# A change to a kernel

A Trainium2 kernel in Tile for eight cores. Each change is traced through the code before it is run; then its result is given, and at the end why.

## The inputs

From the reference program:

~~~python
D_MODEL = 2048
BATCH = 1
SEQ = 256
DEPTH = 1
CHUNK = 64
Q_BLOCK = 128
EPS = 1e-6
DA_HEADS = 8
DA_HEAD_DIM = 128
DA_V_DIM = 2 * DA_HEAD_DIM
DA_WIDTH = DA_HEADS * DA_V_DIM
MLA_HEADS = 16
MLA_Q_RANK = 768
MLA_KV_RANK = 512
MLA_NOPE_DIM = 128
MLA_ROPE_DIM = 64
MLA_V_DIM = 128
MLA_QK_DIM = MLA_NOPE_DIM + MLA_ROPE_DIM
MLA_WIDTH = MLA_HEADS * MLA_V_DIM
ROPE_THETA = 10000.0
D_FF = 5632
IN_SPLITS = (
    DA_HEADS * 2 * DA_HEAD_DIM,
    DA_HEADS * 2 * DA_HEAD_DIM,
    DA_WIDTH,
    MLA_Q_RANK,
    MLA_KV_RANK,
    MLA_ROPE_DIM,
    D_MODEL,
    D_MODEL,
)
N_IN = sum(IN_SPLITS)
kernel_name = 'hybrid_diffattn_mla_macaron'
_drawn_inputs = setup_float32
def setup_float32(seed: int = 0) -> dict:
    key = jax.random.key(0)
    ks = list(jax.random.split(key, 32))
    f32 = jnp.float32
    def w(shape, fan_in):
        return jax.random.normal(ks.pop(), shape, f32) * fan_in ** -0.5
    def g(shape):
        return 1.0 + 0.02 * jax.random.normal(ks.pop(), shape, f32)
    def lam():
        return 0.1 * jax.random.normal(ks.pop(), (DEPTH, DA_HEAD_DIM), f32)
    L = DEPTH
    return {
        'x': jax.random.normal(ks.pop(), (BATCH, SEQ, D_MODEL), f32),
        'ffn1_norm_g': g((L, D_MODEL)),
        'ffn1_w1': w((L, D_MODEL, D_FF), D_MODEL),
        'ffn1_w3': w((L, D_MODEL, D_FF), D_MODEL),
        'ffn1_w2': w((L, D_FF, D_MODEL), D_FF),
        'mix_norm_g': g((L, D_MODEL)),
        'w_in': w((L, D_MODEL, N_IN), D_MODEL),
        'da_q_norm_g': g((L, DA_HEAD_DIM)),
        'da_k_norm_g': g((L, DA_HEAD_DIM)),
        'da_lambda_q1': lam(),
        'da_lambda_k1': lam(),
        'da_lambda_q2': lam(),
        'da_lambda_k2': lam(),
        'da_subln_g': g((L, DA_V_DIM)),
        'mla_q_a_norm_g': g((L, MLA_Q_RANK)),
        'mla_w_qb': w((L, MLA_Q_RANK, MLA_HEADS * MLA_QK_DIM), MLA_Q_RANK),
        'mla_kv_a_norm_g': g((L, MLA_KV_RANK)),
        'mla_w_kvb': w((L, MLA_KV_RANK, MLA_HEADS * (MLA_NOPE_DIM + MLA_V_DIM)), MLA_KV_RANK),
        'mla_q_norm_g': g((L, MLA_QK_DIM)),
        'mla_k_norm_g': g((L, MLA_QK_DIM)),
        'w_branch_a': w((L, DA_WIDTH, D_MODEL), DA_WIDTH),
        'w_branch_b': w((L, MLA_WIDTH, D_MODEL), MLA_WIDTH),
        'w_out': w((L, D_MODEL, D_MODEL), D_MODEL),
        'ffn2_norm_g': g((L, D_MODEL)),
        'ffn2_w1': w((L, D_MODEL, D_FF), D_MODEL),
        'ffn2_w3': w((L, D_MODEL, D_FF), D_MODEL),
        'ffn2_w2': w((L, D_FF, D_MODEL), D_FF),
    }
def setup_float32(seed=0):
    import zlib
    import numpy as np
    out = dict(_drawn_inputs(seed))
    spreads = {}
    factors = {'ffn1_norm_g': 5.754,
     'mix_norm_g': 4.235,
     'da_q_norm_g': 8.0,
     'da_k_norm_g': 7.201,
     'da_subln_g': 7.251,
     'mla_q_a_norm_g': 8.0,
     'mla_kv_a_norm_g': 8.0,
     'mla_q_norm_g': 8.0,
     'mla_k_norm_g': 8.0,
     'ffn2_norm_g': 7.78}
    for name, (base, spread) in spreads.items():
        noise = np.random.default_rng([zlib.crc32(name.encode()), seed]).standard_normal(out[name].shape)
        drawn = base * np.exp(spread * noise) if base else spread * noise
        out[name] = __import__('jax').numpy.asarray(drawn.astype(out[name].dtype))
    for name, factor in factors.items():
        out[name] = (out[name] * factor).astype(out[name].dtype)
    return out
def setup_inputs():
    return {k: jnp.asarray(v).astype(jnp.bfloat16) for k, v in setup_float32(0).items()}
~~~

## The kernel

This version passes the check below. Parts that the changes do not touch are left out, as marked.

~~~python
from contextlib import ExitStack
import numpy as np
import ml_dtypes
import concourse.bass as bass
from concourse import mybir
A8 = ("core_a", "core_b", "hbm")
BF = mybir.dt.bfloat16
F32 = mybir.dt.float32
HF = mybir.dt.float16
AF = mybir.ActivationFunctionType
ALU = mybir.AluOpType
AX = mybir.AxisListType
EPS = 1e-6
GROUPS = [list(range(8))]
NEG = -1.0e30
HSC = 1.0 / 32
def input_shard_spec():
    col = (None, None, A8)
    return {
        "ffn1_w1": col, "ffn1_w3": col, "ffn1_w2": col,
        "ffn2_w1": col, "ffn2_w3": col, "ffn2_w2": col,
        "mla_w_qb": col, "mla_w_kvb": col,
        "w_branch_a": col, "w_branch_b": col, "w_out": col,
        "mix_norm_g": (None, A8), "ffn2_norm_g": (None, A8),
    }
def _tables():
    bf = ml_dtypes.bfloat16
    ident = np.eye(128, dtype=np.float32)
    r64 = np.zeros((64, 64), np.float32)
    for i in range(32):
        r64[i + 32, i] = -1.0
        r64[i, i + 32] = 1.0
    rq = np.zeros((128, 128), np.float32)
    rq[:64, :64] = r64
    rq[64:, 64:] = r64
    dup = np.zeros((128, 128), np.float32)
    dup[:64, :64] = np.eye(64)
    dup[:64, 64:] = np.eye(64)
    rdup = np.zeros((128, 128), np.float32)
    rdup[:64, :64] = r64
    rdup[:64, 64:] = r64
    sel = np.zeros((128, 256), np.float32)
    sel[:64, :128] = 1.0
    sel[64:, 128:] = 1.0
    t = 128 + np.arange(128)[:, None]
    s = np.arange(256)[None, :]
    mask = np.where((s // 64) <= (t // 64), 0.0, NEG).astype(np.float32)
    cb = np.concatenate([ident, rq, dup, rdup, sel, mask], axis=1).astype(bf)
    inv = (10000.0 ** (-np.arange(0, 64, 2, dtype=np.float32) / np.float32(64))).astype(np.float32)
    ang = np.arange(256, dtype=np.float32)[None, :] * inv[np.arange(128) % 32][:, None]
    cf = np.concatenate([np.cos(ang), np.sin(ang)], axis=1).astype(np.float32)
    dist = np.abs(t - s).astype(np.float32)
    slopes = 2.0 ** (-8.0 * np.arange(1, 9, dtype=np.float32) / 8)
    bias = (-slopes[:, None, None] * dist[None] + mask[None]).astype(np.float32)
    c8 = np.zeros((8, 256), np.float32)
    c8[0:3, 0:128] = 1.0 / 768
    c8[3:5, 128:256] = 1.0 / 512
    return cb, cf, bias, c8
class Chain:
    def __init__(self, tc, depth):
        self.tc, self.depth, self.q = tc, depth, []
    def __call__(self, out, in_, after=(), free=False):
        d = self.tc.nc.sync.dma_start(out=out, in_=in_)
        deps = list(after)
        if not free and len(self.q) >= self.depth:
            deps.append(self.q[-self.depth])
        for o in deps:
            self.tc.add_manual_dep(d.ins, o.ins.name, mybir.DependencyInfo(
                mybir.DependencyClass.Sync, mybir.DependencyReason.DATA), reason="load order")
        self.q.append(d)
        return d
def kernel(tc, ins, outs):
    with ExitStack() as es:
        _kernel(tc, ins, outs, es)
def _kernel(tc, ins, outs, es):
    nc = tc.nc
    pid = nc.partition_id()
    cb_np, cf_np, bias_np, c8_np = _tables()
    cb_d = nc.inline_tensor(cb_np, name="cb")
    cf_d = nc.inline_tensor(cf_np, name="cf")
    bias_d = nc.inline_tensor(bias_np, name="biastab")
    c8_d = nc.inline_tensor(c8_np, name="c8tab")
    V, S, T, G = nc.vector, nc.scalar, nc.tensor, nc.gpsimd
    MUL, ADD = ALU.mult, ALU.add
    big = es.enter_context(tc.sbuf_pool(name="big", bufs=1))
    cst = es.enter_context(tc.sbuf_pool(name="cst", bufs=1))
    wk = es.enter_context(tc.sbuf_pool(name="wk", bufs=2))
    pp = es.enter_context(tc.psum_pool(name="ps", bufs=8))
    es.enter_context(tc.manual_schedule(engines={mybir.EngineType.PE, mybir.EngineType.SP,
                                                 mybir.EngineType.DVE, mybir.EngineType.Activation}))
    def bank(shape=(128, 2, 256), dt=F32):
        return pp.tile(list(shape), dt, tag="bank", name="bank")
    def f1(name, shape=(128, 256)):
        return wk.tile(list(shape), F32, name=name, tag="f1", bufs=7)
    def f2(name, shape=(128, 2, 256)):
        return wk.tile(list(shape), F32, name=name, tag="f2", bufs=4)
    def b1(name, dt=BF, shape=(128, 256)):
        return wk.tile(list(shape), dt, name=name, tag="b1", bufs=8)
    def b2(name, dt=BF, shape=(128, 2, 256)):
        return wk.tile(list(shape), dt, name=name, tag="b2", bufs=4)
    class Phase:
        def __init__(self, outs_, n):
            self.cm = tc.collective(replica_groups=GROUPS, shared_outs=list(outs_), sems=n)
            self.cc = self.cm.__enter__()
            self.i = 0
        def ag(self, dst, src, pat):
            r = self.cc.sems[self.i]
            self.i += 1
            inc = self.cc.remote_dma_broadcast_einops(
                dst, src, remote_sem=r, repeat=pat, sizes={"pp": 16} if "pp" in pat else None)
            trig = self.cc.last_trigger
            self.cc.wait_inc(r, inc, acquire=[dst])
            return trig
        def close(self):
            self.cm.__exit__(None, None, None)
    load = Chain(tc, 3)
    p1 = ExitStack()
    ph = p1.enter_context(tc.sbuf_pool(name="ph1", bufs=1))
    hfull = ph.tile([128, 44, 256], HF, name="hfull")
    x1ft_tag = "S3"
    x_in = ins["x"][0].rearrange("(h p) d -> p h d", p=128)
    xs_st = big.tile([128, 2, 2048], BF, name="xst", tag="S3")
    gst1 = cst.tile([16, 128], BF, name="gst1")
    cb = cst.tile([128, 1024], BF, name="cbt")
    nc.scalar.dma_start(out=gst1[:], in_=ins["ffn1_norm_g"][0].rearrange("(k c) -> k c", c=128))
    nc.scalar.dma_start(out=cb[:, 0:128], in_=cb_d[:, 0:128])
    ident = cb[:, 0:128]
    def w13_tiles(l):
        wa = big.tile([128, 16, 768], BF, name="w13a", tag="w13a")
        w1 = ins[f"ffn{l}_w1"][0].rearrange("(k p) n -> p k n", p=128)
        w3 = ins[f"ffn{l}_w3"][0].rearrange("(k p) n -> p k n", p=128)
        return wa, w1, w3
    def load_w13a(wa, w1, w3, cs, after=(), free=False):
        for c in cs:
            ks = slice(4 * c, 4 * c + 4)
            load(wa[:, ks, 0:384], w1[:, ks, 0:384], after=after, free=free)
            load(wa[:, ks, 384:768], w3[:, ks, 0:384], free=free)
    def load_w13b(w1, w3, after, wb, cs, after3=()):
        for c in cs:
            ks = slice(8 * c, 8 * c + 8)
            load(wb[:, ks, 0:320], w1[:, ks, 384:704], after=after)
            load(wb[:, ks, 384:704], w3[:, ks, 384:704], after=after3)
    def tail_copy(wb):
        V.tensor_copy(wb[:, :, 320:384], wb[:, :, 640:704])
    w13a, w1d, w3d = w13_tiles(1)
    for c in range(4):
        load(xs_st[:, :, 512 * c:512 * c + 512], x_in[:, :, 512 * c:512 * c + 512], free=True)
    load_w13a(w13a, w1d, w3d, range(4), free=True)
    gst = cst.tile([16, 128], BF, name="gst")
    glst = cst.tile([16, 128], BF, name="glst")
    G.memset(gst[:], 0.0)
    G.memset(glst[:], 1.0)
    def row(t_, r, ap, c0=0, n=1, w=128):
        G.dma_start(out=t_[r:r + n, c0:c0 + w], in_=ap.rearrange("(n w) -> n w", w=w))
# ... lines 155 to 161 left out
    row(gst, 9, ins["mla_q_norm_g"][0][128:192], c0=64, w=64)
    row(gst, 10, ins["mla_k_norm_g"][0][0:128])
    row(gst, 11, ins["mla_k_norm_g"][0][128:192], w=64)
    row(gst, 12, ins["da_lambda_q1"][0])
    row(gst, 13, ins["da_lambda_k1"][0])
    row(gst, 14, ins["da_lambda_q2"][0])
    row(gst, 15, ins["da_lambda_k2"][0])
    row(glst, 0, ins["mla_q_a_norm_g"][0], n=6)
    row(glst, 6, ins["mla_kv_a_norm_g"][0], n=4)
    w13b = big.tile([128, 16, 704], BF, name="w13b", tag="w13b")
    load_w13b(w1d, w3d, (), w13b, (0, 1))
    xsl = b2("xsl")
    load(xsl[:], x_in[:, :, bass.ds(pid * 256, 256)])
    w2 = big.tile([128, 44, 256], BF, name="w2t", tag="A")
    w2src = ins["ffn1_w2"][0].rearrange("(R c) n -> R c n", R=8)
    for j in range(6):
        nf = 8 if j < 5 else 4
        s_ = w2src[:, 128 * j:128 * j + 16 * nf, :].rearrange("R (pp fl) n -> R pp (fl n)", fl=nf)
        load(w2[:, 8 * j:8 * j + nf, :].rearrange("p f n -> p (f n)"), s_)
    w_in = ins["w_in"][0].rearrange("(k p) n -> p k n", p=128)
    wlat = big.tile([128, 16, 256], BF, name="wlat", tag="SMa")
    win = big.tile([128, 3, 16, 256], BF, name="win", tag="B")
    def load_win(i, base, after):
        for c in range(2):
            ks = slice(8 * c, 8 * c + 8)
            load(win[:, i, ks], w_in[:, ks, bass.ds(base + pid * 256, 256)], after=after)
    rq_m, dup_m, rdup_m = cb[:, 128:256], cb[:, 256:384], cb[:, 384:512]
    sel_m = cb[:, 512:768].rearrange("p (h c) -> p h c", h=2)
    mask = cb[:, 768:1024]
    cf = cst.tile([128, 512], F32, name="cft")
    cosT, sinT = cf[:, 0:256], cf[:, 256:512]
    c8 = cst.tile([8, 256], F32, name="c8t")
    bias = cst.tile([128, 256], F32, name="biast")
    def load_mix(made):
        for c in range(2):
            ks = slice(8 * c, 8 * c + 8)
            load(wlat[:, ks], w_in[:, ks, bass.ds(6144 + pid * 256, 256)], after=[made])
        load_win(1, 2048, [made])
    def load_consts():
        load(cb[:, 128:1024], cb_d[:, 128:1024])
        load(cf[:], cf_d[:, :])
        load(c8[:], c8_d[:, :])
        load(bias[:], bias_d[bass.ds(pid, 1), :, :].rearrange("o p s -> p (o s)"))
    ones_b = cst.tile([128, 128], BF, name="ones_b")
    V.memset(ones_b[:], 1.0)
    ones_f = cst.tile([128, 128], F32, name="ones_f")
    V.memset(ones_f[:], 1.0)
    epsb = cst.tile([128, 1], F32, name="epsb")
    V.memset(epsb[:], EPS)
    S.preload_act_table_set("natural_log_exp_and_others")
    def rstd(dst, src, scale=1.0):
        n = int(np.prod(src.shape[1:]))
        shp = list(src.shape)
        tmp = wk.tile(shp, F32, name="lnt", tag="ln2", bufs=2) if n <= 2 else (f1("lnt", shp) if n <= 256 else f2("lnt", shp))
        S.activation(tmp[:], src, AF.Ln, bias=epsb[:src.shape[0], :], scale=scale)
        S.activation(dst, tmp[:], AF.Exp, scale=-0.5)
    def sigm(e, src):
        S.activation(e, src, AF.Exp, scale=-1.0)
        V.tensor_scalar(e, e, 1.0e37, 1.0, ALU.min, ADD)
        S.activation(e, e, AF.Ln)
        S.activation(e, e, AF.Exp, scale=-1.0)
    pg = bank([128, 16], BF)
    T.transpose(pg[:], gst1[:], cb[0:16, 0:16])
    g1 = cst.tile([128, 16], F32, name="g1")
    V.tensor_copy(g1[:], pg[:])
    xT = big.tile([128, 16, 256], HF, name="xT", tag="Y")
    ssx = cst.tile([128, 2, 4], F32, name="ssx")
    pts = []
    for c in range(4):
        pt = bank([128, 4, 256], BF)
        pts.append(pt)
        for h in range(2):
            for kk in range(4):
                k = 4 * c + kk
                T.transpose(pt[:, kk, h * 128:h * 128 + 128], xs_st[:, h, k * 128:(k + 1) * 128], ident)
        xc = xs_st[:, :, 512 * c:512 * c + 512]
        j0 = b2("junk", BF, (128, 512))
        S.activation(j0[:], xc[:, 0], AF.Square, accum_out=ssx[:, 0, c:c + 1])
        j1 = b2("junk", BF, (128, 512))
        V.scalar_tensor_tensor(j1[:], xc[:, 1], 1.0, xc[:, 1], MUL, MUL, accum_out=ssx[:, 1, c:c + 1])
    ssum = cst.tile([128, 2], F32, name="ssum")
    V.tensor_reduce(ssum[:], ssx[:], AX.X, ADD)
    r1 = cst.tile([128, 2], F32, name="r1")
    rstd(r1[:], ssum[:], scale=1.0 / 2048)
    rb1 = f1("rb1")
    prb = bank([128, 256])
    for h in range(2):
        dg = f1("dg", (128, 128))
        V.tensor_scalar(dg[:], ident, r1[:, h:h + 1], None, MUL)
        T.matmul(prb[:, h * 128:h * 128 + 128], ones_f[:], dg[:], start=True, stop=True)
    V.tensor_copy(rb1[:], prb[:])
    for k in range(16):
        V.scalar_tensor_tensor(xT[:, k, :], pts[k // 4][:, k % 4], g1[:, k:k + 1], rb1[:], MUL, MUL)
    sx = cst.tile([128, 256], F32, name="sx")
    V.tensor_scalar(sx[:], rb1[:], 1.0, None, ALU.min)
    rsxc = cst.tile([128, 2], F32, name="rsxc")
    V.tensor_scalar(rsxc[:], r1[:], 1.0, None, ALU.min)
    V.reciprocal(rsxc[:], rsxc[:])
    rsx = cst.tile([128, 256], F32, name="rsx")
    lsx = f1("lsx")
    S.activation(lsx[:], sx[:], AF.Ln)
    S.activation(rsx[:], lsx[:], AF.Exp, scale=-1.0)
    x1ft = big.tile([128, 2, 8, 256], HF, name="x1f", tag="S3")
    x1f = [x1ft[:, m] for m in range(2)]
    rows_x1 = cst.tile([8, 256], F32, name="rows_x1", tag="rows")
    latf = big.tile([128, 8, 2, 256], HF, name="latf", tag="LM")
    rows_l = cst.tile([8, 256], F32, name="rows_l")
    C1 = Phase([hfull[:], x1ft[:], rows_x1[:], latf[:], rows_l[:]], 11)
    def finish1(blks):
        es_ = [f1("e") for _ in blks]
        for (j, pa, pb, n), e in zip(blks, es_):
            S.activation(e[:n], pa, AF.Exp, scale=-1.0)
        for (j, pa, pb, n), e in zip(blks, es_):
            V.tensor_scalar(e[:n], e[:n], 1.0e37, 1.0, ALU.min, ADD)
        for (j, pa, pb, n), e in zip(blks, es_):
            S.activation(e[:n], e[:n], AF.Ln)
            S.activation(e[:n], e[:n], AF.Exp, scale=-1.0)
        for (j, pa, pb, n), e in zip(blks, es_):
            V.tensor_tensor(e[:n], pa, e[:n], MUL)
            hb = b1("hb", HF)
            made = V.scalar_tensor_tensor(hb[:n], e[:n], HSC, pb, MUL, MUL)
            nf = 8 if j < 5 else 4
            C1.ag(hfull[:, 8 * j:8 * j + nf, :], hb[:n], "R (pp fl) t -> S (R pp) fl t")
        return made
    gT = cst.tile([128, 16], F32, name="gT")
    gl16 = cst.tile([128, 16], F32, name="gl16")
    glat = cst.tile([128, 2], F32, name="glat")
    prod = cst.tile([128, 2], F32, name="prod")
    gqk = cst.tile([128, 1], F32, name="gqk")
    gqkm = cst.tile([128, 1], F32, name="gqkm")
    gsub = cst.tile([128, 2], F32, name="gsub")
    gqs = cst.tile([128, 2], F32, name="gqs")
    x1T = cst.tile([128, 2, 256], F32, name="x1T")
    def small_vectors():
        pg = bank([128, 2, 16], BF)
        T.transpose(pg[:, 0], gst[:], cb[0:16, 0:16])
        T.transpose(pg[:, 1], glst[:], cb[0:16, 0:16])
        V.tensor_copy(gT[:], pg[:, 0])
        V.tensor_copy(gl16[:], pg[:, 1])
        V.tensor_copy(glat[:], gl16[:, bass.ds(pid * 2, 2)])
        V.tensor_tensor(prod[:], gT[:, 12:16:2], gT[:, 13:16:2], MUL)
        V.scalar_tensor_tensor(gqk[:], gT[:, 4:5], 128.0 ** -0.5, gT[:, 5:6], MUL, MUL)
        V.scalar_tensor_tensor(gqkm[:], gT[:, 8:9], 192.0 ** -0.5, gT[:, 10:11], MUL, MUL)
        V.tensor_scalar(gsub[:], gT[:, 6:8], 0.8, None, MUL)
        V.tensor_scalar(gqs[:], gT[:, 8:10], 192.0 ** -0.5, None, MUL)
        pt = bank([128, 4, 128], BF)
        for m in range(2):
            for h in range(2):
                T.transpose(pt[:, 2 * m + h, :], xsl[:, h, m * 128:m * 128 + 128], ident)
        V.tensor_copy(x1T[:], pt[:].rearrange("p (m h) t -> p m (h t)", m=2))
    pss = [bank() for _ in range(3)]
    for k in range(16):
        for j in range(3):
            for z in range(2):
                T.matmul(pss[j][:, z], w13a[:, k, 384 * z + 128 * j:384 * z + 128 * j + 128], xT[:, k, :],
                         start=k == 0 and z == 0, stop=k == 15 and z == 1)
    finish1([(j, pss[j][:, 0], pss[j][:, 1], 128) for j in range(3)])
    tail_copy(w13b)
    for j in range(3, 5):
        p = bank()
        for z in range(2):
            for k in range(16):
                c0 = 384 * z + 128 * (j - 3)
                T.matmul(p[:, z], w13b[:, k, c0:c0 + 128], xT[:, k, :], start=k == 0, stop=k == 15)
        finish1([(j, p[:, 0], p[:, 1], 128)])
        if j == 3:
            small_vectors()
    p = bank([128, 256])
    for k in range(16):
        T.matmul(p[:], w13b[:, k, 256:384], xT[:, k, :], start=k == 0, stop=k == 15)
    made = finish1([(5, p[0:64, :], p[64:128, :], 64)])
    load_mix(made)
    pd_ = [bank([128, 256]) for _ in range(2)]
    def down1(m, j):
        for f in range(8 * j, min(8 * j + 8, 44)):
            T.matmul(pd_[m][:], w2[:, f, m * 128:m * 128 + 128], hfull[:, f, :], start=f == 0, stop=f == 43)
    sqs = []
    def x1_out(m):
        V.scalar_tensor_tensor(x1T[:, m], pd_[m][:], 0.5 / HSC, x1T[:, m], MUL, ADD)
        xg = b1("xg", HF)
        made = V.scalar_tensor_tensor(xg[:], x1T[:, m], gT[:, m:m + 1], sx[:], MUL, MUL)
        C1.ag(x1f[m], xg[:], "R p t -> S p R t")
        sq = b1("sqx")
        S.activation(sq[:], x1T[:, m], AF.Square)
        sqs.append(sq)
        return made
    for m, j in ((0, 0), (0, 1), (0, 2), (1, 0), (0, 3), (1, 1), (0, 4), (0, 5)):
        down1(m, j)
    x1_out(0)
    pl = bank([128, 2])
    T.matmul(pl[:], ones_f[:], prod[:], start=True, stop=True)
    el = cst.tile([128, 2], F32, name="el")
    S.activation(el[:], pl[:], AF.Exp)
    nlam = cst.tile([128, 1], F32, name="nlam")
    V.tensor_tensor(nlam[:], el[:, 1:2], el[:, 0:1], ALU.subtract)
    V.tensor_scalar(nlam[:], nlam[:], -0.2, None, ADD)
    for j in range(2, 6):
        down1(1, j)
    made = x1_out(1)
    load_win(0, 0, [made])
    def proj(p, wfn, ms, first=True, last=True):
        for m in ms:
            for R in range(8):
                T.matmul(p, wfn(2 * R + m), x1f[m][:, R, :], start=(first and m == 0 and R == 0), stop=(last and m == 1 and R == 7))
    def sumrow(phase, rows8, srcs, scale):
        n = rows8.shape[-1]
        pr = bank([1, n])
        for i, s_ in enumerate(srcs):
            T.matmul(pr[:], ones_b[:s_.shape[0], 0:1], s_, start=i == 0, stop=i == len(srcs) - 1)
        r_ = f1("rowt", (1, n))
        made = S.activation(r_[:], pr[:], AF.Copy, scale=scale)
        phase.ag(rows8, r_[:], "R p t -> S (R p) t")
        return made
    def two(ap):
        return ap.unsqueeze(1).to_broadcast([128, 2, 256])
    def colrstd(dst, ps, rt, rt2, n, scale):
        t_ = wk.tile([128, 2, n], F32, name="ct", tag="ct", bufs=2)
        V.tensor_tensor(t_[:], ps, rt2.unsqueeze(2).to_broadcast([128, 2, n]), MUL)
        S.activation(t_[:], t_[:], AF.Ln, bias=epsb[:], scale=scale)
        S.activation(t_[:], t_[:], AF.Exp, scale=-0.5)
        V.tensor_tensor(dst, t_[:], rt.unsqueeze(2).to_broadcast([128, 2, n]), MUL)
    plat, pqb, pkb = bank(), bank(), bank()
    for mo in range(2):
        proj(plat[:, mo], lambda k: wlat[:, k, mo * 128:mo * 128 + 128], [0], mo == 0)
    p1.close()
    p2 = ExitStack()
    ph = p2.enter_context(tc.sbuf_pool(name="ph2", bufs=1, reuse_waits="tile"))
    krz = ph.tile([128, 2, 256], HF, name="krz")
    G.memset(krz[:], 0.0)
    made = sumrow(C1, rows_x1[:], [s_[:] for s_ in sqs], 1.0 / 2048)
    load_win(2, 4096, [made])
    load_consts()
    for mo in range(2):
        proj(pkb[:, mo], lambda k: win[:, 1, k, mo * 128:mo * 128 + 128], [0], mo == 0)
    for mo in range(2):
        proj(plat[:, mo], lambda k: wlat[:, k, mo * 128:mo * 128 + 128], [1], True, mo == 1)
    lat = b2("lat", HF)
    sql = b2("sql")
    V.tensor_scalar(lat[:, 0], plat[:, 0], glat[:, 0:1], None, MUL)
    made = S.activation(lat[:, 1], plat[:, 1], AF.Copy, scale=glat[:, 1:2])
    C1.ag(latf[:], lat[:], "R p m t -> S p R m t")
    S.activation(sql[:], plat[:], AF.Square)
    wqb = big.tile([128, 6, 384], BF, name="wqb", tag="wqb")
    load(wqb[:], ins["mla_w_qb"][0].rearrange("(k p) n -> p k n", p=128), after=[made])
    wqr = big.tile([128, 6, 128], BF, name="wqr")
    wkvb = big.tile([128, 4, 512], BF, name="wkvb", tag="wkvb")
    load(wkvb[:], ins["mla_w_kvb"][0].rearrange("(k p) n -> p k n", p=128))
    for mo in range(2):
        proj(pkb[:, mo], lambda k: win[:, 1, k, mo * 128:mo * 128 + 128], [1], True, mo == 1)
    sqk = b2("sqk")
    S.activation(sqk[:], pkb[:], AF.Square)
    pb = bank([128, 256])
    T.matmul(pb[:], ones_f[0:8, :], rows_x1[:], start=True, stop=True)
    pc = bank([128, 16])
    def cols(c0, rows8, rhs):
        for h in range(2):
            T.matmul(pc[:, c0 + h:c0 + h + 1], rows8[:, h * 128:h * 128 + 128], rhs, start=True, stop=True)
    cols(0, rows_x1, ones_f[0:8, 0:1])
    rbx = cst.tile([128, 256], F32, name="rbx", tag="rbx")
    rtx = cst.tile([128, 2], F32, name="rtx")
    rtx2 = cst.tile([128, 2], F32, name="rtx2")
    rstd(rbx[:], pb[:])
    rstd(rtx[:], pc[:, 0:2])
    V.tensor_tensor(rbx[:], rbx[:], rsx[:], MUL)
    rbx2 = rsx
    V.tensor_tensor(rbx2[:], rbx[:], rbx[:], MUL)
    proj(pqb[:, 0], lambda k: win[:, 0, k, 0:128], [0])
    psk = bank()
    for m in range(2):
        T.matmul(psk[:, m], ones_b[:], sqk[:, m], start=True, stop=True)
    made = sumrow(C1, rows_l[:], [sql[:, 0], sql[:, 1]], 1.0)
    wg = big.tile([128, 2, 16, 256], BF, name="wg", tag="A")
    for i, base in enumerate((7488, 9536)):
        for c in range(2):
            ks = slice(8 * c, 8 * c + 8)
            load(wg[:, i, ks], w_in[:, ks, bass.ds(base + pid * 256, 256)], after=[made] if i == 0 and c == 0 else ())
    w13a, w1d, w3d = w13_tiles(2)
    load_w13a(w13a, w1d, w3d, (0,))
    proj(pqb[:, 0], lambda k: win[:, 0, k, 0:128], [1])
    v_ = f2("v_")
    V.tensor_tensor(v_[:], psk[:], two(rbx2[:]), MUL)
    V.tensor_tensor(rtx[:], rtx[:], rsxc[:], MUL)
    V.tensor_tensor(rtx2[:], rtx[:], rtx[:], MUL)
    rsd = f2("rsd")
    rstd(rsd[:], v_[:], scale=1.0 / 128)
    q16 = ph.tile([128, 2, 256], HF, name="q16")
    sqq = b2("sqq")
    V.tensor_tensor(rsd[:], rsd[:], two(rbx[:]), MUL)
    kn = ph.tile([128, 2, 256], HF, name="kn")
    for m in range(2):
        V.scalar_tensor_tensor(kn[:, m], pkb[:, m], gqk[:], rsd[:, m], MUL, MUL)
    proj(pqb[:, 1], lambda k: win[:, 0, k, 128:256], [0, 1])
    S.activation(sqq[:], pqb[:], AF.Square)
    V.tensor_copy(q16[:], pqb[:])
    vd = ph.tile([128, 2, 256], BF, name="vd")
    def vproj(p, h, ms):
        for m in ms:
            for R in range(8):
                T.matmul(p, x1f[m][:, R, h * 128:h * 128 + 128], win[:, 2, 2 * R + m, :],
                         start=m == 0 and R == 0, stop=m == 1 and R == 7)
    pv = bank()
    vproj(pv[:, 0], 0, [0])
    for h in range(2):
        for m in range(2):
            T.matmul(pc[:, 4 + 2 * h + m:5 + 2 * h + m], sqq[:, m, h * 128:h * 128 + 128], ones_b[:, 0:1], start=True, stop=True)
    rsqc = cst.tile([128, 2, 2], F32, name="rsqc")
    colrstd(rsqc[:], pc[:, 4:8].rearrange("p (h m) -> p h m", h=2), rtx[:], rtx2[:], 2, 1.0 / 128)
    def soft_max(ps_s, rs, addend, nk):
        sc = f2("sc")
        for m in range(2):
            V.scalar_tensor_tensor(sc[:, m, :nk], ps_s[:, m], rs[:, m:m + 1], addend, MUL, ADD)
        nm = wk.tile([128, 2], F32, name="nm", bufs=4)
        V.tensor_reduce(nm[:], sc[:, :, :nk], AX.X, ALU.max, negate=True)
        return sc, nm
    def soft_exp(sc, nm, nk):
        sm = wk.tile([128, 2], F32, name="sm", bufs=4)
        for m in range(2):
            S.activation(sc[:, m, :nk], sc[:, m, :nk], AF.Exp, bias=nm[:, m:m + 1], accum_out=sm[:, m:m + 1])
        return sc, sm
    def soft_sum(sm):
        rs = wk.tile([128, 2], F32, name="rsm", bufs=4)
        V.reciprocal(rs[:], sm[:])
        return rs
    pss_ = []
    for h in range(2):
        nk = 128 * (h + 1)
        ps_s = bank()
        for m in range(2):
            T.matmul(ps_s[:, m, :nk], q16[:, m, h * 128:h * 128 + 128], kn[:, m, :nk], start=True, stop=True)
        pss_.append(ps_s)
    vproj(pv[:, 0], 0, [1])
    krs = f1("krs", (64, 256))
    V.tensor_tensor(krs[:], latf[0:64, 5, 0, :], rbx[0:64, :], MUL)
    krg = b1("krg", HF, (64, 256))
    S.activation(krg[:], krs[:], AF.Copy, scale=gT[:64, 11:12])
    sqr = b1("sqr", BF, (64, 256))
    G.tensor_tensor(sqr[:], krs[:], krs[:], MUL)
    for h in range(2):
        G.tensor_copy(wqr[:, :, 64 * h:64 * h + 64], wqb[:, :, 192 * h + 128:192 * h + 192])
    sts = []
    sts.append(soft_max(pss_[0][:, :, :128], rsqc[:, 0], bias[:, 128:256], 128))
    pbl = bank([128, 256])
    T.matmul(pbl[:], c8[:, 128:256], rows_l[:], start=True, stop=True)
    cols(8, rows_l, c8[:, 0:1])
    cols(10, rows_l, c8[:, 128:129])
    sts.append(soft_max(pss_[1][:], rsqc[:, 1], bias[:], 256))
    sts[0] = soft_exp(*sts[0], 128)
    rbk = sx
    vl = f1("vl")
    V.tensor_tensor(vl[:], pbl[:], rbx2[:], MUL)
    sts[1] = soft_exp(*sts[1], 256)
    rstd(rbk[:], vl[:])
    V.tensor_tensor(rbk[:], rbk[:], rbx[:], MUL)
    rtl = cst.tile([128, 2, 2], F32, name="rtl")
    colrstd(rtl[:], pc[:, 8:12].rearrange("p (z h) -> p h z", z=2), rtx[:], rtx2[:], 2, 1.0)
    rtq2 = cst.tile([128, 2], F32, name="rtq2")
    V.tensor_tensor(rtq2[:], rtl[:, :, 0], rtl[:, :, 0], MUL)
    vproj(pv[:, 1], 1, [0, 1])
    def lf(f):
        return latf[:, f // 2, f % 2, :]
    pmk = bank()
    for h in range(2):
        for f in range(4):
            T.matmul(pmk[:, h], wkvb[:, f, 256 * h:256 * h + 128], lf(6 + f), start=f == 0, stop=f == 3)
    for h in range(2):
        S.activation(vd[:, h], pv[:, h], AF.Copy, scale=rtx[:, h:h + 1])
    mk = ph.tile([128, 2, 256], F32, name="mk")
    V.tensor_tensor(mk[:], pmk[:], two(rbk[:]), MUL)
    pmr = bank([128, 256])
    for f in range(6):
        T.matmul(pmr[:], wqr[:, f, :], lf(f), start=f == 0, stop=f == 5)
    sqmk = b2("sqmk")
    S.activation(sqmk[:], mk[:], AF.Square)
    qr0 = b1("qr0", HF)
    S.activation(qr0[:], pmr[:], AF.Copy, scale=gqs[:, 1:2])
    sqr_q = b1("sqr_q")
    S.activation(sqr_q[:], pmr[:], AF.Square)
    tq1, tq2 = f1("tk1"), f1("tk2")
    G.tensor_tensor(tq1[:], qr0[:], cosT, MUL)
    pmq = bank()
# ... lines 542 to 545 left out
    for h in range(2):
        T.matmul(pk2[:, h], ones_b[:], sqmk[:, h], start=True, stop=False)
        T.matmul(pk2[:, h], ones_b[:64], sqr[:], start=False, stop=True)
    pdr = bank()
    T.matmul(pdr[:, 0], dup_m[:64], krg[:], start=True, stop=True)
    T.matmul(pdr[:, 1], rdup_m[:64], krg[:], start=True, stop=True)
    prq = bank([128, 256])
    T.matmul(prq[:], rq_m, qr0[:], start=True, stop=True)
    mq = ph.tile([128, 2, 256], HF, name="mq")
    S.activation(mq[:], pmq[:], AF.Copy, scale=gqkm[:])
    rsk = f2("rsk")
    rstd(rsk[:], pk2[:], scale=1.0 / 192)
    sqm = b2("sqm")
    S.activation(sqm[:], pmq[:], AF.Square)
    pds = []
    for h in range(2):
# ... lines 562 to 564 left out
        c1 = wk.tile([128, 1], F32, name="c1", bufs=4)
        V.tensor_tensor(c1[:], rs[:, 1:2], nlam[:], MUL)
        t1 = f1("t1")
        V.tensor_scalar(t1[:, :nk], pe[:, 1, :nk], c1[:], None, MUL)
        pd = b1("pd")
        V.scalar_tensor_tensor(pd[:, :nk], pe[:, 0, :nk], rs[:, 0:1], t1[:, :nk], MUL, ADD)
        pds.append(pd)
    krr, tk1, tk2 = f1("krr"), f1("tk1"), f1("tk2")
    V.tensor_tensor(tk1[:], pdr[:, 0], cosT, MUL)
    V.tensor_tensor(tk2[:], pdr[:, 1], sinT, MUL)
    V.tensor_tensor(krr[:], tk1[:], tk2[:], ADD)
    V.tensor_tensor(tq2[:], prq[:], sinT, MUL)
    qrn = b1("qrn", HF)
    V.tensor_tensor(qrn[:], tq1[:], tq2[:], ADD)
    mkn = ph.tile([128, 2, 256], HF, name="mkn")
# ... lines 580 to 582 left out
    eg = cst.tile([128, 4, 256], F32, name="eg")
    gts = []
    def gate_mm(i, ms=(0, 1)):
        if i % 2 == 0 and ms[0] == 0:
            gts.append(bank())
        proj(gts[i // 2][:, i % 2], lambda k: wg[:, i // 2, k, (i % 2) * 128:(i % 2) * 128 + 128], ms)
    def gate_ev(i):
        e = f2("ge")
        V.tensor_tensor(e[:], gts[i][:], two(rbx[:]), MUL)
        sigm(eg[:, 2 * i:2 * i + 2], e[:])
    pmv = bank()
    for h2 in range(2):
        for f in range(4):
            T.matmul(pmv[:, h2], latf[:, 3 + f // 2, f % 2, h2 * 128:h2 * 128 + 128],
                     wkvb[:, f, :].rearrange("p (h z c) -> p h z c", h=2, z=2)[:, :, 1, :], start=f == 0, stop=f == 3)
    pT = ph.tile([128, 2, 256], BF, name="pTd")
    for h in range(2):
        ptp = bank([128, 2, 128], BF)
        for kb in range(h + 1):
            T.transpose(ptp[:, kb], pds[h][:, kb * 128:kb * 128 + 128], ident)
        S.copy(pT[:, 0:h + 1, h * 128:h * 128 + 128], ptp[:, 0:h + 1])
    for hf in range(2):
        for h in range(2):
            c = 12 + 2 * hf + h
            T.matmul(pc[:, c:c + 1], sqm[:, h, hf * 128:hf * 128 + 128], ones_b[:, 0:1], start=True, stop=False)
            T.matmul(pc[:, c:c + 1], sqr_q[:, hf * 128:hf * 128 + 128], sel_m[:, h, 0:1], start=False, stop=True)
    mrsq = cst.tile([128, 2, 2], F32, name="mrsq")
    colrstd(mrsq[:], pc[:, 12:16].rearrange("p (h m) -> p h m", h=2), rtl[:, :, 0], rtq2[:], 2, 1.0 / 192)
    C1.close()
    yyf = big.tile([128, 2, 8, 2, 256], BF, name="yyf", tag="Y")
    yaf = yyf[:, 0]
    ybf = yyf[:, 1].rearrange("p R m t -> p (R m t)").rearrange("p (h R m t) -> p h R m t", h=2, R=8, m=2)
    mgf = big.tile([128, 2, 8, 2, 128], BF, name="mgf", tag="LM")
    x2f = big.tile([128, 2, 8, 2, 128], BF, name="x2f", tag="SMa")
    rows_x2t = cst.tile([8, 2, 128], F32, name="rows_x2", tag="rows")
    rows_x2 = [rows_x2t[:, i] for i in range(2)]
    C2 = Phase([yyf[:], mgf[:], x2f[:], rows_x2t[:]], 9)
    gate_mm(0)
    po = bank()
    for eb in range(2):
        T.matmul(po[:, eb], vd[:, 0, eb * 128:eb * 128 + 128], pT[:, 0], start=True, stop=False)
        T.matmul(po[:, eb, 128:256], vd[:, 1, eb * 128:eb * 128 + 128], pT[:, 1, 128:256], start=False, stop=True)
    sqo = b2("sqo")
    S.activation(sqo[:], po[:], AF.Square)
    mv = ph.tile([128, 2, 256], BF, name="mv")
    for hf in range(2):
        S.activation(mv[:, hf], pmv[:, hf], AF.Copy, scale=rtl[:, hf, 1:2])
    for hf in range(2):
        nk = 128 * (hf + 1)
# ... lines 632 to 646 left out
    ya = ph.tile([128, 2, 256], BF, name="ya")
    mpT = ph.tile([128, 2, 2, 256], BF, name="mpT")
    yb = b2("yb", BF, (128, 2, 2, 128))
    def mla_out(hf):
        ptp = bank([128, 2, 2, 128], BF)
        for h in range(2):
            for kb in range(hf + 1):
                T.transpose(ptp[:, h, kb], pns[hf][:, h, kb * 128:kb * 128 + 128], ident)
        S.copy(mpT[:, :, 0:hf + 1, hf * 128:hf * 128 + 128], ptp[:, :, 0:hf + 1])
    def mla_pv(hf):
        po_ = bank([128, 2, 128])
        for h in range(2):
            for kb in range(hf + 1):
                T.matmul(po_[:, h], mv[:, kb, h * 128:h * 128 + 128], mpT[:, h, kb, hf * 128:hf * 128 + 128],
                         start=kb == 0, stop=kb == hf)
        made = S.copy(yb[:, hf], po_[:])
        C2.ag(ybf[:, hf], yb[:, hf], "R p m t -> S p R m t")
        return made
# ... lines 665 to 684 left out
    wabo = big.tile([128, 3, 16, 256], BF, name="wabo", tag="B")
# ... lines 686 to 691 left out
    w13b = big.tile([128, 16, 704], BF, name="w13b", tag="w13b")
    x2T = big.tile([128, 2, 256], F32, name="x2T", tag="wkvb")
    x2tok = big.tile([128, 2, 256], F32, name="x2tok", tag="wqb")
    def half_mm(i, src):
        p = bank([128, 2, 128])
        for m in range(2):
            for k in range(16):
                T.matmul(p[:, m], wabo[:, i, k, m * 128:m * 128 + 128], src[:, k // 2, k % 2, :], start=k == 0, stop=k == 15)
        return p
# ... lines 701 to 709 left out
        made = V.tensor_tensor(mg[:], tb[:], ta[:], ADD)
# ... lines 711 to 714 left out
    def row2(hf):
        sumrow(C2, rows_x2[hf], [sq2[hf][:, m] for m in range(2)], 1.0 / 2048)
    identf = cst.tile([128, 128], F32, name="identf")
    V.tensor_copy(identf[:], ident)
    def tok_x2(h):
        pt = bank([128, 2, 128])
        for m in range(2):
            T.transpose(pt[:, m], x2T[:, m, h * 128:h * 128 + 128], identf[:])
        V.tensor_copy(x2tok[:, h], pt[:].rearrange("p m c -> p (m c)"))
# ... lines 724 to 742 left out
    w2 = big.tile([128, 44, 256], BF, name="w2t", tag="A")
# ... lines 744 to 748 left out
    rb2 = cst.tile([128, 256], F32, name="rb2", tag="rbx")
    def bc2(hf):
        pb = bank([128, 128])
        T.matmul(pb[:], ones_f[0:8, :], rows_x2[hf], start=True, stop=True)
        rstd(rb2[:, hf * 128:hf * 128 + 128], pb[:])
    def finish2(dst, pa, pb, ra, rbp, n, w):
        u = f1("u2", (128, w))
        V.tensor_tensor(u[:n], pa, ra, MUL)
        e = f1("e2", (128, w))
        sigm(e[:n], u[:n])
        t_ = f1("t2", (128, w))
        V.tensor_tensor(t_[:n], pb, rbp, MUL)
        V.tensor_tensor(u[:n], u[:n], e[:n], MUL)
        V.tensor_tensor(dst, u[:n], t_[:n], MUL)
    def w2blk(j, z):
        if j < 3:
            return lambda k: w13a[:, k, 384 * z + 128 * j:384 * z + 128 * j + 128]
        return lambda k: w13b[:, k, 384 * z + 128 * (j - 3):384 * z + 128 * (j - 3) + 128]
    def up2(j, hf):
        p = bank([128, 2, 128])
        for z in range(2):
            w = w2blk(j, z)
            for k in range(16):
                T.matmul(p[:, z], w(k), x2f[:, hf, k // 2, k % 2, :], start=k == 0, stop=k == 15)
        return p
    pend = []
    for pr in range(2):
        for hf in range(2):
# ... lines 777 to 779 left out
            if pr == 0:
                if hf == 0:
                    row2(1)
                    C2.close()
                    hA = ph.tile([128, 2, 2, 8, 2, 128], BF, name="hA")
                    h4 = ph.tile([128, 8, 256], BF, name="h4")
                    h5 = ph.tile([128, 4, 256], BF, name="h5")
# ... lines 787 to 812 left out
    ogt = big.tile([128, 2, 8, 256], BF, name="ogt", tag="Y")
# ... lines 814 to 828 left out
~~~

## The check

Each version is built for the chip and then run in the instruction-level simulator with its race detector on. The run must end, and the outputs must be finite and agree with the reference within bounds. A version can fail by a data race, a semaphore race, a deadlock, NaN or inf, wrong values, a read of memory that it has not written, or a refusal by the build. The simulator fills memory that was never written with NaN and refuses most reads of bytes that still belong to an earlier tile. Tile gives a tile its slot at its first write; tiles of one tag take their slots in the order in which the code first writes them, while other ready work may be reordered; a deadlock over slots is found when the kernel is built.

## Change 1, to the kernel above

~~~diff
--- before.py
+++ after.py
@@ -14,6 +14,7 @@
 GROUPS = [list(range(8))]
 NEG = -1.0e30
 HSC = 1.0 / 32
+WARM = 32
 def input_shard_spec():
     col = (None, None, A8)
     return {
@@ -59,7 +60,7 @@
 class Chain:
     def __init__(self, tc, depth):
         self.tc, self.depth, self.q = tc, depth, []
-    def __call__(self, out, in_, after=(), free=False):
+    def __call__(self, out, in_, after=(), free=False, count=True):
         d = self.tc.nc.sync.dma_start(out=out, in_=in_)
         deps = list(after)
         if not free and len(self.q) >= self.depth:
@@ -67,14 +68,15 @@
         for o in deps:
             self.tc.add_manual_dep(d.ins, o.ins.name, mybir.DependencyInfo(
                 mybir.DependencyClass.Sync, mybir.DependencyReason.DATA), reason="load order")
-        self.q.append(d)
+        if count:
+            self.q.append(d)
         return d
 def kernel(tc, ins, outs):
     with ExitStack() as es:
         _kernel(tc, ins, outs, es)
 def _kernel(tc, ins, outs, es):
     nc = tc.nc
-    pid = nc.partition_id()
+    pid = nc.sync.partition_id()
     cb_np, cf_np, bias_np, c8_np = _tables()
     cb_d = nc.inline_tensor(cb_np, name="cb")
     cf_d = nc.inline_tensor(cf_np, name="cf")
@@ -168,6 +170,7 @@
     row(gst, 15, ins["da_lambda_k2"][0])
     row(glst, 0, ins["mla_q_a_norm_g"][0], n=6)
     row(glst, 6, ins["mla_kv_a_norm_g"][0], n=4)
+    pidg = G.partition_id()
     w13b = big.tile([128, 16, 704], BF, name="w13b", tag="w13b")
     load_w13b(w1d, w3d, (), w13b, (0, 1))
     xsl = b2("xsl")
@@ -197,11 +200,11 @@
             ks = slice(8 * c, 8 * c + 8)
             load(wlat[:, ks], w_in[:, ks, bass.ds(6144 + pid * 256, 256)], after=[made])
         load_win(1, 2048, [made])
-    def load_consts():
-        load(cb[:, 128:1024], cb_d[:, 128:1024])
-        load(cf[:], cf_d[:, :])
-        load(c8[:], c8_d[:, :])
-        load(bias[:], bias_d[bass.ds(pid, 1), :, :].rearrange("o p s -> p (o s)"))
+    def load_consts(made):
+        load(cb[:, 128:1024], cb_d[:, 128:1024], after=[made], free=True, count=False)
+        load(cf[:], cf_d[:, :], free=True, count=False)
+        load(c8[:], c8_d[:, :], free=True, count=False)
+        load(bias[:], bias_d[bass.ds(pid, 1), :, :].rearrange("o p s -> p (o s)"), free=True, count=False)
     ones_b = cst.tile([128, 128], BF, name="ones_b")
     V.memset(ones_b[:], 1.0)
     ones_f = cst.tile([128, 128], F32, name="ones_f")
@@ -220,53 +223,55 @@
         V.tensor_scalar(e, e, 1.0e37, 1.0, ALU.min, ADD)
         S.activation(e, e, AF.Ln)
         S.activation(e, e, AF.Exp, scale=-1.0)
+    xT = big.tile([128, 16, 256], HF, name="xT", tag="Y")
+    identh = cst.tile([128, 128], HF, name="identh")
+    G.tensor_copy(identh[:], ident)
     pg = bank([128, 16], BF)
     T.transpose(pg[:], gst1[:], cb[0:16, 0:16])
     g1 = cst.tile([128, 16], F32, name="g1")
-    V.tensor_copy(g1[:], pg[:])
-    xT = big.tile([128, 16, 256], HF, name="xT", tag="Y")
+    pw = bank([128, 128])
+    for i in range(WARM):
+        T.matmul(pw[:], ident, ident, start=True, stop=True)
     ssx = cst.tile([128, 2, 4], F32, name="ssx")
-    pts = []
     for c in range(4):
-        pt = bank([128, 4, 256], BF)
-        pts.append(pt)
-        for h in range(2):
-            for kk in range(4):
-                k = 4 * c + kk
-                T.transpose(pt[:, kk, h * 128:h * 128 + 128], xs_st[:, h, k * 128:(k + 1) * 128], ident)
         xc = xs_st[:, :, 512 * c:512 * c + 512]
-        j0 = b2("junk", BF, (128, 512))
-        S.activation(j0[:], xc[:, 0], AF.Square, accum_out=ssx[:, 0, c:c + 1])
-        j1 = b2("junk", BF, (128, 512))
-        V.scalar_tensor_tensor(j1[:], xc[:, 1], 1.0, xc[:, 1], MUL, MUL, accum_out=ssx[:, 1, c:c + 1])
+        j0 = xT[:, 2 * c:2 * c + 2].rearrange("p k t -> p (k t)")
+        S.activation(j0, xc[:, 0], AF.Square, accum_out=ssx[:, 0, c:c + 1])
+        j1 = xT[:, 8 + 2 * c:10 + 2 * c].rearrange("p k t -> p (k t)")
+        V.scalar_tensor_tensor(j1, xc[:, 1], 1.0, xc[:, 1], MUL, MUL, accum_out=ssx[:, 1, c:c + 1])
     ssum = cst.tile([128, 2], F32, name="ssum")
     V.tensor_reduce(ssum[:], ssx[:], AX.X, ADD)
     r1 = cst.tile([128, 2], F32, name="r1")
     rstd(r1[:], ssum[:], scale=1.0 / 2048)
-    rb1 = f1("rb1")
-    prb = bank([128, 256])
-    for h in range(2):
-        dg = f1("dg", (128, 128))
-        V.tensor_scalar(dg[:], ident, r1[:, h:h + 1], None, MUL)
-        T.matmul(prb[:, h * 128:h * 128 + 128], ones_f[:], dg[:], start=True, stop=True)
-    V.tensor_copy(rb1[:], prb[:])
-    for k in range(16):
-        V.scalar_tensor_tensor(xT[:, k, :], pts[k // 4][:, k % 4], g1[:, k:k + 1], rb1[:], MUL, MUL)
-    sx = cst.tile([128, 256], F32, name="sx")
-    V.tensor_scalar(sx[:], rb1[:], 1.0, None, ALU.min)
-    rsxc = cst.tile([128, 2], F32, name="rsxc")
-    V.tensor_scalar(rsxc[:], r1[:], 1.0, None, ALU.min)
-    V.reciprocal(rsxc[:], rsxc[:])
-    rsx = cst.tile([128, 256], F32, name="rsx")
-    lsx = f1("lsx")
-    S.activation(lsx[:], sx[:], AF.Ln)
-    S.activation(rsx[:], lsx[:], AF.Exp, scale=-1.0)
+    V.tensor_copy(g1[:], pg[:])
+    xn = hfull[:, 0:16].rearrange("p (h k) t -> p h (k t)", h=2)
+    pts = []
+    def xscale(c):
+        cs = slice(512 * c, 512 * c + 512)
+        S.activation(xn[:, 0, cs], xs_st[:, 0, cs], AF.Copy, scale=r1[:, 0:1])
+        V.tensor_scalar(xn[:, 1, cs], xs_st[:, 1, cs], r1[:, 1:2], None, MUL)
+    def xtrans(c):
+        pt = bank([128, 4, 256], HF)
+        for kk in range(4):
+            k = 4 * c + kk
+            for h in range(2):
+                T.transpose(pt[:, kk, h * 128:h * 128 + 128], xn[:, h, k * 128:(k + 1) * 128], identh[:])
+        for kk in range(4):
+            k = 4 * c + kk
+            if kk == 3:
+                S.activation(xT[:, k, :], pt[:, kk], AF.Copy, scale=g1[:, k:k + 1])
+            else:
+                V.tensor_scalar(xT[:, k, :], pt[:, kk], g1[:, k:k + 1], None, MUL)
+    for c in range(2):
+        xscale(c)
+    for c in range(2):
+        xtrans(c)
+        xscale(c + 2)
     x1ft = big.tile([128, 2, 8, 256], HF, name="x1f", tag="S3")
     x1f = [x1ft[:, m] for m in range(2)]
     rows_x1 = cst.tile([8, 256], F32, name="rows_x1", tag="rows")
     latf = big.tile([128, 8, 2, 256], HF, name="latf", tag="LM")
     rows_l = cst.tile([8, 256], F32, name="rows_l")
-    C1 = Phase([hfull[:], x1ft[:], rows_x1[:], latf[:], rows_l[:]], 11)
     def finish1(blks):
         es_ = [f1("e") for _ in blks]
         for (j, pa, pb, n), e in zip(blks, es_):
@@ -298,7 +303,7 @@
         T.transpose(pg[:, 1], glst[:], cb[0:16, 0:16])
         V.tensor_copy(gT[:], pg[:, 0])
         V.tensor_copy(gl16[:], pg[:, 1])
-        V.tensor_copy(glat[:], gl16[:, bass.ds(pid * 2, 2)])
+        G.tensor_copy(glat[:], gl16[:, bass.ds(pidg * 2, 2)])
         V.tensor_tensor(prod[:], gT[:, 12:16:2], gT[:, 13:16:2], MUL)
         V.scalar_tensor_tensor(gqk[:], gT[:, 4:5], 128.0 ** -0.5, gT[:, 5:6], MUL, MUL)
         V.scalar_tensor_tensor(gqkm[:], gT[:, 8:9], 192.0 ** -0.5, gT[:, 10:11], MUL, MUL)
@@ -311,11 +316,28 @@
         V.tensor_copy(x1T[:], pt[:].rearrange("p (m h) t -> p m (h t)", m=2))
     pss = [bank() for _ in range(3)]
     for k in range(16):
+        if k in (4, 8):
+            xtrans(k // 4 + 1)
         for j in range(3):
             for z in range(2):
                 T.matmul(pss[j][:, z], w13a[:, k, 384 * z + 128 * j:384 * z + 128 * j + 128], xT[:, k, :],
                          start=k == 0 and z == 0, stop=k == 15 and z == 1)
+    C1 = Phase([hfull[:], x1ft[:], rows_x1[:], latf[:], rows_l[:]], 11)
     finish1([(j, pss[j][:, 0], pss[j][:, 1], 128) for j in range(3)])
+    rsxc = cst.tile([128, 2], F32, name="rsxc")
+    V.tensor_scalar(rsxc[:], r1[:], 1.0, None, ALU.min)
+    prb = bank([128, 256])
+    for h in range(2):
+        dg = f1("dg", (128, 128))
+        V.tensor_scalar(dg[:], ident, rsxc[:, h:h + 1], None, MUL)
+        T.matmul(prb[:, h * 128:h * 128 + 128], ones_f[:], dg[:], start=True, stop=True)
+    V.reciprocal(rsxc[:], rsxc[:])
+    sx = cst.tile([128, 256], F32, name="sx")
+    V.tensor_copy(sx[:], prb[:])
+    rsx = cst.tile([128, 256], F32, name="rsx")
+    lsx = f1("lsx")
+    S.activation(lsx[:], sx[:], AF.Ln)
+    S.activation(rsx[:], lsx[:], AF.Exp, scale=-1.0)
     tail_copy(w13b)
     for j in range(3, 5):
         p = bank()
@@ -347,7 +369,7 @@
         return made
     for m, j in ((0, 0), (0, 1), (0, 2), (1, 0), (0, 3), (1, 1), (0, 4), (0, 5)):
         down1(m, j)
-    x1_out(0)
+    load_consts(x1_out(0))
     pl = bank([128, 2])
     T.matmul(pl[:], ones_f[:], prod[:], start=True, stop=True)
     el = cst.tile([128, 2], F32, name="el")
@@ -390,7 +412,6 @@
     G.memset(krz[:], 0.0)
     made = sumrow(C1, rows_x1[:], [s_[:] for s_ in sqs], 1.0 / 2048)
     load_win(2, 4096, [made])
-    load_consts()
     for mo in range(2):
         proj(pkb[:, mo], lambda k: win[:, 1, k, mo * 128:mo * 128 + 128], [0], mo == 0)
     for mo in range(2):
@@ -401,13 +422,14 @@
     made = S.activation(lat[:, 1], plat[:, 1], AF.Copy, scale=glat[:, 1:2])
     C1.ag(latf[:], lat[:], "R p m t -> S p R m t")
     S.activation(sql[:], plat[:], AF.Square)
+    for mo in range(2):
+        proj(pkb[:, mo], lambda k: win[:, 1, k, mo * 128:mo * 128 + 128], [1], True, mo == 1)
+    made = sumrow(C1, rows_l[:], [sql[:, 0], sql[:, 1]], 1.0)
     wqb = big.tile([128, 6, 384], BF, name="wqb", tag="wqb")
     load(wqb[:], ins["mla_w_qb"][0].rearrange("(k p) n -> p k n", p=128), after=[made])
     wqr = big.tile([128, 6, 128], BF, name="wqr")
     wkvb = big.tile([128, 4, 512], BF, name="wkvb", tag="wkvb")
     load(wkvb[:], ins["mla_w_kvb"][0].rearrange("(k p) n -> p k n", p=128))
-    for mo in range(2):
-        proj(pkb[:, mo], lambda k: win[:, 1, k, mo * 128:mo * 128 + 128], [1], True, mo == 1)
     sqk = b2("sqk")
     S.activation(sqk[:], pkb[:], AF.Square)
     pb = bank([128, 256])
@@ -429,12 +451,11 @@
     psk = bank()
     for m in range(2):
         T.matmul(psk[:, m], ones_b[:], sqk[:, m], start=True, stop=True)
-    made = sumrow(C1, rows_l[:], [sql[:, 0], sql[:, 1]], 1.0)
     wg = big.tile([128, 2, 16, 256], BF, name="wg", tag="A")
     for i, base in enumerate((7488, 9536)):
         for c in range(2):
             ks = slice(8 * c, 8 * c + 8)
-            load(wg[:, i, ks], w_in[:, ks, bass.ds(base + pid * 256, 256)], after=[made] if i == 0 and c == 0 else ())
+            load(wg[:, i, ks], w_in[:, ks, bass.ds(base + pid * 256, 256)])
     w13a, w1d, w3d = w13_tiles(2)
     load_w13a(w13a, w1d, w3d, (0,))
     proj(pqb[:, 0], lambda k: win[:, 0, k, 0:128], [1])
~~~

### Trace

1. The diff in order:
- `WARM = 32` and `count` in `Chain`: new constant; uncounted loads stay out of `self.q`.
- `pid` becomes `nc.sync.partition_id()`, and `pidg = G.partition_id()` is added.
- `load_consts(made)`: the four constant loads become free and uncounted. They move to just after `x1_out(0)`.
- Prologue: `identh` (fp16), `pw` bank, squares' junk put into `xT`, `xn` placed in `hfull[:, 0:16]`, fp16 transposes, evacuation by S and V.
- `C1 = Phase(...)` moves below the first up-projection loop.
- `glat` copy moves to G.
- `xtrans(2)` and `xtrans(3)` enter the k loop. `rsxc`, `sx` and `rsx` move below `finish1`.
- `sumrow(C1, rows_l...)` moves ahead of the `wqb` load. `wg` loses its `after`.

2. Does any load lose an order that correctness needs? `after` and `self.q[-self.depth]` only add edges, and Tile tracks data edges itself. The four constant loads write `cb[:, 128:1024]`, `cf`, `c8` and `bias`. The early reads of `cb` (`ident`, `cb[0:16, 0:16]`) use columns 0 to 127, which are disjoint. SP order: `load_mix`, the four constants behind `x1_out(0)`, then `load_win(0, ...)` behind `x1_out(1)`. `x1_out(0)` needs `w2`, issued far earlier, and `hfull`, so no cycle forms. The first reads (`c8`, `bias`, `mask`, `cosT`) come later in the code.

3. Is each partition value used on its own engine? Printed uses of `pid` are inside `load`, which is `nc.sync.dma_start`: `xsl`, `load_win`, `wlat`, `bias`, `wg`. The one former V use became `G.tensor_copy(glat[:], gl16[:, bass.ds(pidg * 2, 2)])`, with SBUF on both sides, so GpSimd's ban on PSUM is not touched. `pid` uses in left-out lines cannot be seen. For core 7 the slice is 14:16 of 16 columns, in bounds. `gl16` is written by V just before.

4. Junk in `xT`: for c=0, `j0` covers k 0,1 and `j1` covers 8,9; for c=3 they cover 6,7 and 14,15. Each view is 2 × 256 = 512 elements, matching `xc[:, 0]`. All 16 k slices are rewritten by `xtrans` before the matmuls read them. S's junk in k=0 precedes V's write in k=0, a tracked write-after-write. The sums go to fp32 `ssx`, all eight columns written.

5. Shape of `xn`: `hfull[:, 0:16]` with h=2 gives 8 × 256 = 2048 columns per half. `xscale(0)` writes 0:512 of both halves, `xscale(3)` 1536:2048. `xtrans(c)` reads columns 512c to 512c+511, written by `xscale(c)` in code order: 0, 1 first; `xscale(2)` after `xtrans(0)`; `xscale(3)` after `xtrans(1)`. Transposes take fp16 in, `identh` fp16, and an fp16 bank: 4 × 256 × 2 = 2048 bytes, one bank. Each output run is 128 even, aligned slots, so the two-slot PSUM write rule for transposes in the Trainium skill's "PSUM — Partial Sum Buffer" is met.

6. Is every `xT[:, k]` written before its matmul? `xtrans(0)` and `xtrans(1)` give k 0 to 7. At k=4, `4 // 4 + 1` = 2 gives 8 to 11; at k=8, 3 gives 12 to 15. k=8 reads what k=4 made, k=12 reads what k=8 made, k=15 the last. V holds scale0, scale1, evac0, scale2, evac1, scale3, evac2, evac3; none waits on a matmul later than its transposes.

7. Banks, eight slots by first write: `pg`, `pw`, `pt0`, `pt1`, `pss` 0 to 2, `pt2`, then `pt3` as ninth. `pt3` needs a freed slot; `pg`'s is freed by `V.tensor_copy(g1[:], pg[:])`, which precedes it on V. `prb` needs a freed slot too; `pw`'s matmuls have finished. No wait turns back. The transposes clear written-bits in their own banks only, so the open `pss` groups (`start=k == 0 and z == 0`) survive. S (`kk == 3`) and V read one `pt` bank; within one tensor Tile orders two engines on the same bank.

8. The riskiest question: can a peer write `hfull` while this core still transposes `xn`? Block j=0 lands in `hfull[:, 0:8]`, where `xn` half 0 lies. The last reads are in `xtrans(3)` at k=8. `C1 = Phase([hfull[:], ...])` is now entered after the loop, so those reads are earlier accesses of a tile listed in `shared_outs`, and peers wait for a core's ready signal. The same entry guards `x1ft`, which shares tag `S3` with `xs_st`, last read by `xscale(3)`. Had the entry stayed in its old place, `xtrans(2)` and `xtrans(3)` would have followed it; the move removes that.

9. Values: `xn` is x times `r1`, near unit size; `xT` multiplies by `g1` near 6, well inside fp16. The row factor and `g1` are each applied once, as before. `sx`: `dg` uses `rsxc` = min(r1, 1), and `V.reciprocal(rsxc[:], rsxc[:])` follows both `dg` writes on V. The matmul with ones broadcasts each diagonal, so `sx` equals the former min. `sx` is first read in `x1_out(0)`, later. `rb1` has no printed reader left.

10. `f1` slots (7): e, e, e, dg, dg, lsx, then the next e's; the eighth reuses the first e, consumed in `finish1`. The dropped `junk` only eases `b2`.

11. Collective count: six `hfull`, two `x1f`, `rows_x1`, `latf`, `rows_l` make 11, in the same order on each core, against 11 semaphores. The moved `sumrow` follows `S.activation(sql[:], plat[:], ...)`, so `sql` is written; its PE matmul sits after the `pkb` projection. `wqb`'s `after=[made]` now names the `rows_l` activation, which does not need `wqb`. `wg` takes tag `A` and waits for `w2`'s readers by slot release.

12. Space grows by `identh`, 256 bytes. Printed tiles: `big` 145,408; `hfull` 22,528; `f1`, `f2`, `b1`, `b2` 23,552; large constants about 19,456; small ones and small work tiles about 1,440. That is near 212,384, or 212,640 with `identh`, against about 208 KiB. `ph2` tiles with `hA`, `h4` and `h5` would exceed `hfull`, though the lines between them are left out; those three alone equal 22,528. The sum fits but left-out tiles could shift it, so this stays a small doubt.

13. `WARM` matmuls read loaded `ident` and write `pw`, which nobody reads; one engine writes it in order.

14. Weighed: no certain fault appears. Remaining doubts are the narrow space and unseen uses of `pid`. The riskiest new access is the scratch `xn` in `hfull`, closed by `C1 = Phase([hfull[:], ...], 11)` standing after the last `xtrans`. The forecast is that the version passes.

Verdict before the run: it passes the check (chance of passing: 82 in 100).

### Result

The version passed the check.

## Why change 1 passed

A near version failed with a data race:

~~~text
concourse.bass_interp.WorkerRaceCondition: Worker process crashed during simulation: 1 (exit code 1), 2 (exit code 1), 3 (exit code 1), 4 (exit code 1), 5 (exit code 1), 6 (exit code 1), 7 (exit code 1)
Worker 1 raised bass_rust.RaceCondition: Multi-core race on hfull_113: prior op issued by core 0, current op issued by core 7 (detected on core 0)
WRITE(hfull_113) without proper synchronization with prior op READ(hfull_113) which is core 0 PE instruction #147, but this WRITE is only synchronized with core 0 PE instructions through #98.
[cut]
~~~

From that version to this one:

~~~diff
--- before.py
+++ after.py
@@ -273,5 +273,4 @@
     latf = big.tile([128, 8, 2, 256], HF, name="latf", tag="LM")
     rows_l = cst.tile([8, 256], F32, name="rows_l")
-    C1 = Phase([hfull[:], x1ft[:], rows_x1[:], latf[:], rows_l[:]], 11)
     def finish1(blks):
         es_ = [f1("e") for _ in blks]
@@ -324,4 +323,5 @@
                 T.matmul(pss[j][:, z], w13a[:, k, 384 * z + 128 * j:384 * z + 128 * j + 128], xT[:, k, :],
                          start=k == 0 and z == 0, stop=k == 15 and z == 1)
+    C1 = Phase([hfull[:], x1ft[:], rows_x1[:], latf[:], rows_l[:]], 11)
     finish1([(j, pss[j][:, 0], pss[j][:, 1], 128) for j in range(3)])
     rsxc = cst.tile([128, 2], F32, name="rsxc")
~~~

The easiest place to break is `xn = hfull[:, 0:16].rearrange("p (h k) t -> p h (k t)", h=2)`: the change uses part of a shared collective buffer as local scratch. Peers push block j=0 into `hfull[:, 0:8]`, which is half 0 of `xn`, and block j=1 into `hfull[:, 8:16]`, which is half 1. If the phase is entered too early, they can do so while `xtrans(2)` and `xtrans(3)` still read `xn` inside the `for k in range(16)` loop. What keeps it right is that `C1 = Phase([hfull[:], x1ft[:], ...], 11)` stands after that loop. Entering the phase is where this core tells peers that its `shared_outs` may be written; only accesses already traced are covered.

The near version differs only in that line, which stood before `finish1` and the loop. Its message reports core 7's WRITE on `hfull_113` against core 0's READ, PE instruction #147, while the write is synchronized with core 0's PE only through #98. Only `xtrans(2)` and `xtrans(3)` hold PE reads of `xn` traced after the early `Phase`, and the numbers fit the first of them. Before the early `Phase` stand 49 PE calls (one for `pg`, 32 warm-up matmuls and 16 transposes), which at a weight load and a matmul each end at #98. The 24 matmuls of k 0 to 3 bring the count to #146, so #147 is the first instruction of `xtrans(2)`. Moving the line puts those reads under the ready signal. The rule comes from the message and the two positions of the line. `x1ft`, sharing tag `S3` with `xs_st`, did not need the move: the last reads of `xs_st`, in `xscale(3)`, are traced before either position of the line.

On a chip. No chip run of this version is shown, and a pass in the simulator leaves that open.

The trace in hindsight. The forecast was right. Step 8 decided it: it named the `hfull` scratch, the peers' writes into columns 0 to 7 and the moved `Phase`, and the near version's race confirms what the earlier place would do. Step 9 is false in "`sx` is first read in `x1_out(0)`": `S.activation(lsx[:], sx[:], AF.Ln)` reads it first. Nothing turns on it, because that line also stands after `V.tensor_copy(sx[:], prb[:])` and Tile tracks the dependency. Step 10 holds: `lnt` has two columns and takes tag `ln2`, so the printed `f1` order is e, e, e, dg, dg, lsx, e, and the eighth, the e of j=4, reuses the first. Step 11's eleven counts (6+2+1+1+1) and step 7's ninth bank for `pt3` hold. Steps 3 and 12 rested partly on left-out lines; the pass settles both the space doubt and the unseen uses of `pid` for the build and simulator.

To carry over. When a change borrows a buffer listed in a collective's `shared_outs` as local scratch, check that every local read of that scratch is traced before the phase that lets peers write it is entered, including reads moved into a later loop.
